# A change to a kernel

A Trainium2 kernel in raw Bass. Each change is traced through the code before it is run; then its result is given, and at the end why.

## The inputs

From the reference program:

~~~python
D_MODEL = 1024
BATCH = 1
SEQ = 512
DEPTH = 1
CHUNK = 64
EPS = 1e-6
FFN_DIM = 2816
GLA_HEADS = 4
GLA_DK = D_MODEL // 2
GLA_DV = D_MODEL
GLA_HK = GLA_DK // GLA_HEADS
GLA_HV = GLA_DV // GLA_HEADS
GLA_GK_RANK = 16
GLA_GATE_NORM = 16.0
SSM_D_INNER = 2 * D_MODEL
SSM_HEADDIM = 64
SSM_HEADS = SSM_D_INNER // SSM_HEADDIM
SSM_GROUPS = 8
SSM_HPG = SSM_HEADS // SSM_GROUPS
SSM_DSTATE = 128
SSM_CONV = 4
SSM_CONV_DIM = SSM_D_INNER + 2 * SSM_GROUPS * SSM_DSTATE
ATT_HEADS = 16
ATT_HD = D_MODEL // ATT_HEADS
ATT_W = ATT_HEADS * ATT_HD
ATT_LEFT_CHUNKS = 8
ATT_MAX_REL = 256
N_BRANCH = 3
IN_SIZES = (GLA_DK, GLA_DK, GLA_DV, GLA_DV, GLA_GK_RANK, SSM_D_INNER, SSM_CONV_DIM, SSM_HEADS, ATT_W, ATT_W, ATT_W, N_BRANCH * D_MODEL)
N_IN = sum(IN_SIZES)
kernel_name = 'hybrid_gla_ssd_chunkattn_macaron'
F32 = jnp.float32
~~~

The reference program's inputs, by name, type and shape:

~~~text
x: float32 [1, 512, 1024]
ffn1_norm: float32 [1, 1024]
ffn1_w_gate: float32 [1, 1024, 2816]
ffn1_w_up: float32 [1, 1024, 2816]
ffn1_w_down: float32 [1, 2816, 1024]
mix_norm: float32 [1, 1024]
w_in: float32 [1, 1024, 15408]
gla_w_gk: float32 [1, 16, 512]
gla_b_gk: float32 [1, 512]
gla_norm: float32 [1, 256]
ssm_conv_w: float32 [1, 4, 4096]
ssm_conv_b: float32 [1, 4096]
ssm_dt_bias: float32 [1, 32]
ssm_A_log: float32 [1, 32]
ssm_D: float32 [1, 32]
ssm_norm: float32 [1, 2048]
attn_rel_bias: float32 [1, 513, 16]
gate_bias: float32 [1, 3072]
w_branch_gla: float32 [1, 1024, 1024]
w_branch_ssm: float32 [1, 2048, 1024]
w_branch_attn: float32 [1, 1024, 1024]
w_out: float32 [1, 1024, 1024]
ffn2_norm: float32 [1, 1024]
ffn2_w_gate: float32 [1, 1024, 2816]
ffn2_w_up: float32 [1, 1024, 2816]
ffn2_w_down: float32 [1, 2816, 1024]
final_norm: float32 [1024]
~~~

## The kernel

This version passes the check below. Parts that the changes do not touch are left out, as marked.

~~~python
from contextlib import ExitStack
import numpy as np
import concourse.bass as bass
from concourse import mybir
F32 = mybir.dt.float32
F32R = mybir.dt.float32r
ALU = mybir.AluOpType
ACT = mybir.ActivationFunctionType
P = 128
T = 512
D = 1024
KT = D // P
FFN = 2816
FT = FFN // P
TT = T // P
CH = 64
NCH = T // CH
HG = 4
NG = 8
HPG = 4
HS = NG * HPG
NQ = 4
# ... lines 23 to 27 left out
SLAB = 1024
RING = 3
# ... lines 30 to 34 left out
N_GLA = N_MERGE1 + 3 * KT
N_ATT = N_GLA + 6 * HG
N_MERGE2 = N_ATT + 6 * NQ
N_OUT = N_MERGE2 + 4 * KT
N_FFN2 = N_OUT + KT
N_DOWN2 = N_FFN2 + 2 * FT
N_SLABS = N_DOWN2 + 3 * KT
DOWN_K = ((0, 8), (8, 15), (15, 22))
W_SSM = 1
W_MERGE1 = W_SSM + 6 * NG
# ... lines 45 to 51 stand in the diff
NCST = C_DTB + HS
class At:
    def __init__(self, k, i=0, per=0):
        self.k, self.i, self.per = k, i, per
    def __add__(self, d):
        return At(self.k + d, self.i, self.per)
    @property
    def value(self):
        return self.k + self.per * self.i if self.per else self.k
    @property
    def slot(self):
        return self.k % RING
    @property
    def turn(self):
        return self.k // RING + ((self.per // RING) * self.i if self.per else 0)
    @property
    def free(self):
        return self.turn + 1
    @property
    def read(self):
        return self.turn + 2
# ... lines 73 to 95 left out
def after(name, r, j=0):
# ... lines 97 to 99 left out
def build(nc, a, out):
    ctx = ExitStack()
    with ctx:
# ... lines 103 to 105 left out
        UH = sb("UH", [P, KT, T], F32R)
        UL = sb("UL", [P, KT, T], F32R)
        RAW = sb("RAW", [P, RING, SLAB])
        WH = sb("WH", [P, RING, SLAB], F32R)
        WL = sb("WL", [P, RING, SLAB], F32R)
        cst = sb("cst", [P, NCST])
# ... lines 112 to 121 left out
        SC = sb("SC", [P, 24, HS])
# ... lines 123 to 125 left out
        minus_a = sb("minus_a", [P, HS])
# ... lines 127 to 143 left out
        XT = sb("XT", [P, 2, T], F32, w)
        BT = sb("BT", [P, T], F32, w)
        CT = sb("CT", [P, T], F32, w)
# ... lines 147 to 151 left out
        dtw = sb("dtw", [P, 6, P], F32, prep)
# ... lines 153 to 159 left out
        SS = sb("SS", [P, NCH, 256], F32, w)
# ... lines 161 to 166 left out
        GH = sb("GH", [P, KT, T], F32R, r)
        GL = sb("GL", [P, KT, T], F32R, r)
# ... lines 169 to 175 left out
        GO = sb("GO", [P, TT, 256], F32, w)
# ... lines 177 to 179 left out
        AH = sb("AH", [P, KT, T], F32R, r)
        AL = sb("AL", [P, KT, T], F32R, r)
# ... lines 182 to 194 left out
        AQ, AK = [None, None], [None, None]
# ... lines 196 to 210 left out
        MH = sb("MH", [P, KT, T], F32R, w)
        ML = sb("ML", [P, KT, T], F32R, w)
        w.close()
        r.close()
        G = ctx.enter_context(nc.psum_tensor("G", [P, 3, T], F32))
        I01 = ctx.enter_context(nc.psum_tensor("I01", [P, 2 * T], F32))
        I2 = ctx.enter_context(nc.psum_tensor("I2", [P, T], F32))
        I34 = ctx.enter_context(nc.psum_tensor("I34", [P, 2 * T], F32))
        sems = {}
        def sem(name):
            sems[name] = ctx.enter_context(nc.semaphore(name))
            return sems[name]
        slab_landed = [sem(f"slab_landed{s}") for s in range(RING)]
        split_hi, split_lo, slab_done = sem("split_hi"), sem("split_lo"), sem("slab_done")
        g_free = [sem(f"g_free{s}") for s in range(3)]
        gate_scaled, gate_ready, gate_rms, hid_ready, hh_ready, hl_ready = (
            sem("gate_scaled"), sem("gate_ready"), sem("gate_rms"), sem("hid_ready"), sem("hh_ready"), sem("hl_ready"))
        h_updated, squared, acc_updated = sem("h_updated"), sem("squared"), sem("acc_updated")
        acc_clear = sem("acc_clear")
        norm_sums, norm_var, norm_rstd, norm_diag, norm_bc = (
            sem("norm_sums"), sem("norm_var"), sem("norm_rstd"), sem("norm_diag"), sem("norm_bc"))
        ut_ready, uh_ready, ul_ready = sem("ut_ready"), sem("uh_ready"), sem("ul_ready")
        rms_ready, raw_read, raw_taps = sem("rms_ready"), sem("raw_read"), sem("raw_taps")
        x_landed = [sem(f"x_landed{s}") for s in range(KT // 2)]
        cst_landed, wgk_landed = sem("cst_landed"), sem("wgk_landed")
# ... lines 236 to 242 stand in the diff
        taps = sem("taps")
        for group in ROUND.values():
            for name in group:
                sem(name)
        def inc(ins, name):
            return ins.then_inc(sems[name], 1)
        HID0, GATE0, RES0 = 2, 1, 2
        def update(c):
            bank, k = c % 2, c // 2 % 2
# ... lines 252 to 257 stand in the diff
            sp.dma_start(cst[:], a["cst"]).then_inc(cst_landed, 16)
            slabs = a["slabs"]
            def load(n):
# ... lines 261 to 278 left out
        def _(pool):
            for name, k in ROUND["gpsimd"].items():
                pool.sem_inc(sems[name], k)
            step = [0]
            def link(ins):
                step[0] += 1
                ins.then_inc(consts, 1)
                pool.wait_ge(consts, step[0])
# ... lines 287 to 314 left out
            def ffn(f):
                def tile(ft, t):
                    pool.wait_ge(gate_ready, FT * f + ft + 1)
                    nc.gpsimd.tensor_tensor(hid[:, t, :], hid[:, t, :], rms[:], ALU.mult).then_inc(gate_rms, 1)
                tile(0, 0)
# ... lines 320 to 325 stand in the diff
            for m in range(KT):
# ... lines 327 to 332 stand in the diff
            nc.gpsimd.memset(RM[:], 1.0).then_inc(gk_pool, 1)
            pool.wait_ge(gk_pool, 1)
# ... lines 335 to 346 left out
        def _(pe):
            for name, k in ROUND["tensor"].items():
                pe.sem_inc(sems[name], k)
            mm = nc.tensor.matmul
            def need_slab(n):
                pe.wait_ge(split_lo, n.value + 1)
            def blocks(dst, n, k0, k1, RH, RL, begin, end):
                last_ins = None
                for which, (W, R) in enumerate(((WH, RH), (WH, RL), (WL, RH))):
                    for k in range(k0, k1):
                        last_ins = mm(dst, W[:, n.slot, (k - k0) * P:(k - k0 + 1) * P], R[:, k, :],
                                      start=begin and which == 0 and k == k0,
                                      stop=end and which == 2 and k == k1 - 1)
                return last_ins
# ... lines 361 to 378 stand in the diff
                        if ready is not None:
                            pe.wait_ge(ready, 8 * stage + k + 1)
                        ins = mm(dst, W[:, n.slot, k * P:(k + 1) * P], R[:, k, :],
                                 start=which == 0 and k == 0, stop=which == 2 and k == KT - 1)
                ins.then_inc(slab_done, 1)
            def fm_by_tile(dst, n, stage=None):
                need_slab(n)
                for k in range(KT):
                    if stage is not None:
                        pe.wait_ge(ul_ready, 8 * stage + k + 1)
                    for which, (W, R) in enumerate(((WH, UH), (WH, UL), (WL, UH))):
                        ins = mm(dst, W[:, n.slot, k * P:(k + 1) * P], R[:, k, :],
                                 start=which == 0 and k == 0, stop=which == 2 and k == KT - 1)
# ... lines 392 to 408 stand in the diff
            def bank_read(wn):
                pe.wait_ge(g_free[wn.slot], wn.read)
            def norm_total(k):
# ... lines 412 to 414 left out
                for j in range(TT):
                    ins = mm(I2[:, j:j + 1], acc[:, j * P:(j + 1) * P], ones[:, 0:1], start=True, stop=True)
# ... lines 417 to 448 left out
            def dt_turn():
                bank_read(At(0))
                for j in range(TT):
                    ins = nc.tensor.transpose(I01[:, j * 32:(j + 1) * 32], dtv[32:64, j * P:(j + 1) * P],
# ... lines 453 to 459 stand in the diff
                for c in range(NCH):
                    dst = I2[:, 32 * (c // 2):32 * (c // 2) + 32] if c % 2 else \
                        I01[:, T + 256 + 16 * c:T + 288 + 16 * c]
                    ins = mm(dst, ones[half(c), :], SC[half(c), c // 2, :], start=True, stop=True)
                ins.then_inc(dt_pe, 1)
# ... lines 465 to 512 left out
            def turn_back(src, dst, ready, g, done):
                pe.wait_ge(sems[ready], last(ready, g))
                for f in range(2):
                    for j in range(TT):
                        ins = nc.tensor.transpose(dst[:, f * T + j * P:f * T + (j + 1) * P],
                                                  src[:, j, f * P:(f + 1) * P], ident[:])
                inc(ins, done)
# ... lines 520 to 534 left out
            def output(n, wn, RH, RL):
                bank_free(wn)
                fm(G[:, wn.slot, :], n, RH, RL)
# ... lines 538 to 563 left out
            pe.wait_ge(dt_act, 6)
# ... lines 565 to 583 left out
            for hd in range(HG):
                dst = (I01[:, 0:T], I01[:, T:], I34[:, 0:T], I34[:, T:])[hd]
# ... lines 586 to 595 left out
            def gla_a(hd):
                pe.wait_ge(sems["gla_qh"], after("gla_qh", hd))
                bank_read(At(W_GLA + 6 * hd + 3))
                for c in range(NCH):
                    ins = mm(I2[half(c), (c // 2) * CH:(c // 2 + 1) * CH], KH[:, c * CH:(c + 1) * CH],
                             QH[:, c * CH:(c + 1) * CH], start=True, stop=True)
                inc(ins, "gla_a_done")
                pe.wait_ge(sems["gla_lo"], last("gla_lo", hd - 1))
                for j in range(TT):
                    ins = nc.tensor.transpose(I34[:, j * P:(j + 1) * P], KT_[:, j * P:(j + 1) * P], ident[:])
                inc(ins, "gla_kt_turned")
            def gla_u(hd):
                pe.wait_ge(sems["gla_kt_copied"], after("gla_kt_copied", hd))
                for s in range(2):
                    bank_read(At(W_GLA + 6 * hd + 1 + s))
                pe.wait_ge(sems["gla_o_ready"], last("gla_o_ready", hd - 1))
                for c in range(4):
                    ins = mm(update(c), KK[half(c), c // 2, :], GV[half(c), c // 2, :],
                             start=True, stop=True)
                inc(ins, "gla_u_done")
                for c in range(4, 7):
                    ins = mm(update(c), KK[half(c), c // 2, :], GV[half(c), c // 2, :],
                             start=True, stop=True)
                inc(ins, "gla_u_done")
            def gla_o(hd):
                pe.wait_ge(sems["gla_a_masked"], after("gla_a_masked", hd))
                pe.wait_ge(sems["gla_chain"], last("gla_chain", hd))
                pe.wait_ge(sems["gla_qt"], after("gla_qt", hd))
                for c in range(NCH):
                    j, s = c // 2, half(c)
                    dst = I01[s, j * 256:(j + 1) * 256]
                    mm(dst, GA[s, j, :], GV[s, j, :], start=True, stop=False)
                    ins = mm(dst, QT[:, c * CH:(c + 1) * CH], GS[:, c, :], start=False, stop=True)
                inc(ins, "gla_o_done")
# ... lines 630 to 636 left out
            def att_s(q, e):
# ... lines 638 to 644 left out
                for i in (3, 2, 0, 1):
                    dst = {3: I01[:, 0:512], 2: I01[:, 512:896], 0: I01[:, 896:1024], 1: I2[:, 0:256]}[i]
# ... lines 647 to 649 left out
            def att_turn(q, e):
# ... lines 651 to 658 left out
                for i in range(TT):
                    for b in range(i + 1):
                        col = PT_OFF[b] + (i - b) * P
                        dst = I34[:, col:col + P] if b != 2 else I2[:, 256 + (i - b) * P:256 + (i - b + 1) * P]
                        ins = nc.tensor.transpose(dst, PR[:, P_OFF[i] + b * P:P_OFF[i] + (b + 1) * P], ident[:])
                inc(ins, "att_turned")
            def att_pv(q, e):
                if e == 0:
                    for t in (4, 5):
                        bank_read(At(W_ATT + 6 * q + t))
                pe.wait_ge(sems["att_pt_a"], after("att_pt_a", q, e))
                pe.wait_ge(sems["att_pt_b"], after("att_pt_b", q, 2 * e + 1))
                for i in range(TT):
                    for b in range(i + 1):
                        col = PT_OFF[b] + (i - b) * P
# ... lines 674 to 731 stand in the diff
            norm_total(3)
            norm_spread(3)
        @block.scalar
        def _(act):
            for name, k in ROUND["scalar"].items():
# ... lines 737 to 742 stand in the diff
                if isinstance(n.value, int) and n.value >= N_SLABS:
                    return
                act.wait_ge(slab_landed[n.slot], 16 * n.turn + 16)
                if n.k >= RING:
                    act.wait_ge(slab_done, n.value - RING + 1)
                nc.scalar.copy(WH[:, n.slot, :], RAW[:, n.slot, :]).then_inc(split_hi, 1)
            def raw_hi(m, stage):
                k = (0, 1, None, 2)[stage]
                if k == 0:
                    act.wait_ge(x_landed[m // 2], 16)
                else:
                    act.wait_ge(h_updated, RES0 + 8 * (k - 1) + m + 1)
                A(UH[:, bass.ds(m, 1), :].rearrange("p a t -> p (a t)"), h[:, bass.ds(m, 1), :].rearrange("p a t -> p (a t)"),
                  ACT.Copy, scale=cst[:, bass.ds((C_N1, C_NM, C_N2)[k] + m, 1)]).then_inc(uh_ready, 1)
# ... lines 757 to 767 left out
            def ffn(f):
                n0, nd = (N_FFN1, N_DOWN1) if f == 0 else (N_FFN2, N_DOWN2)
                act.preload_act_table_set("silu_and_others")
                def tile(ft, n, t):
# ... lines 772 to 775 left out
                    if not isinstance(ft, int):
                        hi(n + 3)
# ... lines 778 to 780 left out
                    hi(n + 4)
                tile(0, At(n0), 0)
                with act.Fori(0, FT // 3) as i:
# ... lines 784 to 794 stand in the diff
                        down(2 * i + t, At(nd + 3 * t, i, 6), t)
                for m in (KT - 2, KT - 1):
                    down(m, At(nd + 3 * m), m % 2)
            def dt_exp():
                act.wait_ge(dt_dve, DT_ABS)
                A(dtw[:, 2, :], dtw[:, 1, :], ACT.Exp, scale=-1.0).then_inc(dt_act, 1)
                A(minus_a[:], cst[:, C_ALOG:C_ALOG + HS], ACT.Exp).then_inc(dt_act, 1)
            def decay_exps():
                act.wait_ge(dt_pe, 2)
                flat = SC[:].rearrange("p r h -> p (r h)")
                A(flat[:, 12 * HS:16 * HS], I01[:, T:T + 128], ACT.Exp).then_inc(dt_act, 1)
                A(flat[:, 8 * HS:12 * HS], I01[:, T + 128:T + 256], ACT.Exp).then_inc(dt_act, 1)
                for odd, src in enumerate((I01[:, T + 256:T + 384], I2[:, 0:128])):
                    A(SC[:, 16 + odd:24:2, :], src.rearrange("p (c h) -> p c h", h=HS), ACT.Exp).then_inc(dt_act, 1)
# ... lines 809 to 872 left out
            for m in range(KT):
                act.wait_ge(ut_ready, m + 1)
                act.wait_ge(*((raw_read, m + 1) if m < KT - 1 else (slab_done, N_SSM + 2)))
                nc.scalar.copy(UH[:, m, :], ut[:, m % 2, :]).then_inc(uh_ready, 1)
# ... lines 877 to 932 left out
            def gla_proj(p, n, wn, inner):
                act.wait_ge(slab_done, n.value + 1)
                act.wait_ge(sems["gla_qt"], last("gla_qt", p - 1))
                nc.scalar.copy(QR[:], G[:, wn.slot, :]).then_inc(g_free[wn.slot], 1)
                hi(n + 3)
                if inner is not None:
                    act.wait_ge(sems["gla_kt_turned"], after("gla_kt_turned", inner))
# ... lines 940 to 943 left out
                for s in range(2):
                    nc.scalar.copy(GV[:, 2 * s:2 * s + 2, :].rearrange("p j c -> p (j c)"),
                                   G[:, (wn + 1 + s).slot, :]).then_inc(g_free[(wn + 1 + s).slot], 1)
# ... lines 947 to 972 left out
            def att_out(q, t, n, wn):
                act.wait_ge(slab_done, n.value + t + 1)
                par, kind, f = q % 2, t % 2, t // 2
                act.wait_ge(sems["att_pv"], last("att_pv", q - 2) if q >= 2 else PER["att_pv"])
                dst = (AQ, AK)[kind][par][:, f, :]
                if kind == 0:
                    ins = nc.scalar.mul(dst, G[:, (wn + t).slot, :], ATT_SCALE)
# ... lines 980 to 986 stand in the diff
                for s in range(2):
                    nc.scalar.copy(AV[:, 2 * s:2 * s + 2, :].rearrange("p j c -> p (j c)"),
                                   G[:, (wn + 4 + s).slot, :]).then_inc(g_free[(wn + 4 + s).slot], 1)
                hi(n + 7)
                hi(n + 8)
# ... lines 992 to 998 left out
            def att_pt(q, e):
                act.wait_ge(sems["att_turned"], after("att_turned", q, e))
                act.wait_ge(sems["att_pv"], after("att_pv", q, e - 1))
                inc(nc.scalar.copy(PT[:, 0:T], I34[:, 0:T]), "att_pt_a")
            hd = HG - 1
            n, wn = At(N_ATT), At(W_ATT)
            load_bias(0)
            load_bias(1)
# ... lines 1007 to 1031 stand in the diff
                    att_exp(q, e)
                    if 4 * q + e + 2 < 16:
# ... lines 1034 to 1055 stand in the diff
        @block.vector
        def _(dve):
            for name, k in ROUND["vector"].items():
# ... lines 1059 to 1066 left out
            def lo(n):
                if isinstance(n.value, int) and n.value >= N_SLABS:
                    return
                dve.wait_ge(split_hi, n.value + 1)
                V.tensor_tensor(WL[:, n.slot, :], RAW[:, n.slot, :], WH[:, n.slot, :].bitcast(F32),
                                ALU.subtract).then_inc(split_lo, 1)
            def accumulate(m, k, slot):
                dve.wait_ge(squared, 8 * k + m + 1)
                dve.wait_ge(acc_updated, RES0 + 8 * k + m)
                V.tensor_tensor(acc[:], acc[:], sq[:, slot, :], ALU.add).then_inc(acc_updated, 1)
# ... lines 1077 to 1079 left out
            def raw_lo(m, stage):
                dve.wait_ge(uh_ready, 8 * stage + m + 1)
                col = (C_N1, C_NM, None, C_N2)[stage]
                V.scalar_tensor_tensor(tile_of(UL, m), tile_of(h, m), cst[:, bass.ds(col + m, 1)],
                                       tile_of(UH, m).bitcast(F32), ALU.mult, ALU.subtract).then_inc(ul_ready, 1)
            def norm_rms(k):
                dve.wait_ge(norm_sums, k + 1)
                V.tensor_scalar(var4[:], I2[:, 0:TT], 1.0 / D, EPS, ALU.mult, ALU.add).then_inc(norm_var, 1)
# ... lines 1088 to 1090 left out
            def take_rms(k):
                dve.wait_ge(norm_bc, k + 1)
                V.tensor_copy(rms[:], I34[:, 0:T]).then_inc(rms_ready, 1)
                dve.wait_ge(rms_ready, k + 1)
            def residual(m, k, n, bank, scale):
                dve.wait_ge(slab_done, n.value + 1)
                V.scalar_tensor_tensor(tile_of(h, m), I01[:, bank * T:(bank + 1) * T], scale, tile_of(h, m),
                                       ALU.mult, ALU.add).then_inc(h_updated, 1)
            def ffn(f):
                n0, nd = (N_FFN1, N_DOWN1) if f == 0 else (N_FFN2, N_DOWN2)
                def tile(ft, n, t):
# ... lines 1102 to 1106 left out
                    V.tensor_tensor(hid[:, t, :], G[:, n.slot, :], rms[:], ALU.mult).then_inc(gate_scaled, 1)
# ... lines 1108 to 1116 left out
                    lo(n + 4)
                tile(0, At(n0), 0)
                with dve.Fori(0, FT // 3) as i:
                    for t in range(3):
                        tile(3 * i + t + 1, At(n0 + 2 * t + 2, i, 6), (t + 1) % 3)
# ... lines 1122 to 1175 stand in the diff
            def norm_mixer():
                def scaled(m):
                    if m >= 2:
                        dve.wait_ge(ul_ready, 16 + m - 1)
                    V.scalar_tensor_tensor(ut[:, m % 2, :], h[:, m, :], cst[:, C_NM + m:C_NM + m + 1], rms[:],
# ... lines 1181 to 1186 left out
                V.tensor_tensor(LR[:], G[0:16, 0, :], rms[0:16, :], ALU.mult).then_inc(lr_ready, 1)
                V.tensor_tensor(dtv[32:64, :], G[32:64, 0, :], rms[32:64, :], ALU.mult).then_inc(g_free[0], 1)
# ... lines 1189 to 1227 left out
            def conv_silu(p, t):
# ... lines 1229 to 1234 left out
                dst = (XT[:, 0, :], XT[:, 1, :], BT[:], CT[:])[t]
# ... lines 1236 to 1305 left out
            def take_output(wn, gate_wn, n, slot, nt):
                dve.wait_ge(g_free[gate_wn.slot], gate_wn.read)
                dve.wait_ge(slab_done, n.value + 1)
                dst = gate_th[:, slot, :] if nt is None else tile_of(merged, nt)
                V.scalar_tensor_tensor(dst, gate_th[:, slot, :], 1.0, G[:, wn.slot, :],
                                       ALU.add, ALU.mult).then_inc(g_free[wn.slot], 1)
            def merge2_part(nt, kind, n, wn, gate_wn):
                if kind in (1, 3):
                    take_output(wn, gate_wn, n, kind // 2, None)
                    dve.wait_ge(g_free[wn.slot], wn.read)
                    if kind == 3:
# ... lines 1317 to 1327 stand in the diff
                merge2_part(nt, kind, At(N_MERGE2 + k), At(W_MERGE2 + k), At(W_MERGE2 + gate))
            clear_acc(0)
            dve.wait_ge(cst_landed, 16)
            V.tensor_scalar(half_gate_bias[:], cst[:, C_GATE:C_GATE + 3 * KT], 0.5, None,
                            ALU.mult).then_inc(half_bias, 1)
            lo(At(0))
# ... lines 1334 to 1343 left out
            def ssm_proj(p, n, wn, inner):
# ... lines 1345 to 1348 left out
                for t in range(4):
# ... lines 1350 to 1352 left out
                    if inner is not None or t >= 2:
                        lo(n + t + 3)
                    if inner is not None:
                        if t == 0:
                            ssm_x(inner)
                        if t == 1:
                            ssm_m(inner)
                            ssm_chain(inner)
# ... lines 1361 to 1368 stand in the diff
                    ssm_scale(inner)
                z_silu(p, wn + 4)
                lo(n + 7)
                lo(n + 8)
                if inner is not None:
                    evict_lo(I01, SH, SL, 2 * inner, ssm_norm_cols, "ssm_hi", inner, "ssm_lo")
# ... lines 1375 to 1399 left out
            for hd in range(HG):
                src = (I01[:, 0:T], I01[:, T:], I34[:, 0:T], I34[:, T:])[hd]
                V.tensor_scalar(BB[:, hd, :], src, cst[:, C_GB + hd:C_GB + hd + 1], None, ALU.add).then_inc(gk_dve, 1)
# ... lines 1403 to 1415 left out
            for hd in range(HG):
# ... lines 1417 to 1421 left out
                V.tensor_tensor_scan(BB[:, hd, :], RM[:], TB[:, hd % 2, :], 0.0, ALU.mult, ALU.add).then_inc(gk_dve, 1)
# ... lines 1423 to 1427 left out
            def gla_proj(p, n, wn, inner):
# ... lines 1429 to 1448 left out
                V.tensor_tensor(KT_[:], G[:, (wn + 3).slot, :], EX[:, 3, :], ALU.mult).then_inc(g_free[(wn + 3).slot], 1)
                lo(n + 6)
                dve.wait_ge(sems["gla_o_ready"], last("gla_o_ready", p - 1))
# ... lines 1452 to 1471 left out
            def gla_out(hd):
# ... lines 1473 to 1475 left out
                dve.wait_ge(sems["gla_turned"], last("gla_turned", hd - 1))
# ... lines 1477 to 1481 left out
            def att_score(q, e):
# ... lines 1483 to 1488 left out
                for k, i in enumerate((3, 2, 0, 1)):
                    src = {3: I01[:, 0:512], 2: I01[:, 512:896], 0: I01[:, 896:1024], 1: I2[:, 0:256]}[i]
                    o, wd = P_OFF[i], (i + 1) * P
                    inc(V.tensor_tensor_reduce(out=PR[:, o:o + wd], in0=src, in1=bias[:, s, T - wd:T], scale=1.0,
                                               scalar=-3.0e38, op0=ALU.add, op1=ALU.max,
                                               accum_out=mx[:, i:i + 1]), "att_scored")
                dve.wait_ge(sems["att_scored"], 16 * (q + 1) + 4 * e + 4)
                dve.wait_ge(sems["att_p"], after("att_p", q, e - 1))
                inc(V.tensor_scalar(ngm[:], mx[:], -1.0, None, ALU.mult), "att_neg")
            def att_rest(q, e):
                dve.wait_ge(sems["att_p"], after("att_p", q, e))
                dve.wait_ge(sems["att_o"], after("att_o", q, e - 1))
                inc(V.reciprocal(rc[:], rs[:]), "att_recip")
                dve.wait_ge(sems["att_turned"], after("att_turned", q, e))
                dve.wait_ge(sems["att_pv"], after("att_pv", q, e - 1))
                inc(V.tensor_copy(PT[:, T:2 * T], I34[:, T:2 * T]), "att_pt_b")
                inc(V.tensor_copy(PT[:, 2 * T:2 * T + 256], I2[:, 256:512]), "att_pt_b")
                dve.wait_ge(sems["att_recip"], after("att_recip", q, e))
                if e == 0:
                    dve.wait_ge(sems["att_o_turned"], last("att_o_turned", q - 1))
                dve.wait_ge(sems["att_pv"], after("att_pv", q, e))
                inc(V.tensor_tensor(AO[:, :, e * CH:(e + 1) * CH],
                                    I01[:, 0:256].rearrange("p (j c) -> p j c", c=CH), bc(rc[:], CH), ALU.mult),
                    "att_o")
            hd = HG - 1
            lo(At(N_ATT + 3))
            gla_a_chain(hd)
            lo(At(N_ATT + 4))
            lo(At(N_ATT + 5))
            gla_out(hd)
            lo(At(N_ATT + 6))
            evict_lo(I34, GH, GL, 2 * hd, gla_norm_cols, "gla_hi", hd, "gla_lo")
            lo(At(N_ATT + 7))
            lo(At(N_ATT + 8))
            for q in range(NQ):
# ... lines 1524 to 1534 stand in the diff
                else:
                    merge2_head(4)
                evict_lo(I34, AH, AL, 2 * q, (1.0, 1.0), "att_hi", q, "att_lo")
            for k in range(5, 8):
                merge2_head(k)
            with dve.Fori(0, 2) as i:
                for k in range(12):
                    wn = At(W_MERGE2 + 8 + k, i, 12)
# ... lines 1543 to 1551 stand in the diff
            dve.wait_ge(norm_bc, 4)
            for m in range(KT):
# ... lines 1554 to 1560 stand in the diff
MAX_REL = 256
def fm_slabs(w):
# ... lines 1563 to 1570 left out
    for c, (k0, k1) in enumerate(DOWN_K):
# ... lines 1572 to 1575 left out
def lay_out(i):
# ... lines 1577 to 1609 left out
    cst = np.zeros((P, NCST), np.float32)
# ... lines 1611 to 1645 left out
~~~

## The check

Each version is built for the chip and then run in the instruction-level simulator with its race detector on. The run must end, and the outputs must be finite and agree with the reference within bounds. A version can fail by a data race, a semaphore race, a deadlock, NaN or inf, wrong values, a read of memory that it has not written, or a refusal by the build. The simulator fills memory that was never written with NaN and refuses most reads of bytes that still belong to an earlier tile.

## Change 1, to the kernel above

~~~diff
--- before.py
+++ after.py
@@ -45,7 +45,7 @@
 W_GLA = W_MERGE1 + 2 * KT
 W_ATT = W_GLA + 6 * HG
 W_MERGE2 = W_ATT + 6 * NQ
-MERGE2_HEAD = ((0, 0), (0, 1), (0, 2), (1, 0), (1, 1), (0, 3), (1, 2), (1, 3))
+MERGE2_HEAD = ((0, 0), (0, 1), (0, 2), (1, 0), (1, 1), (1, 2), (0, 3), (1, 3))
 C_N1, C_NM, C_N2, C_NF, C_GN, C_GB, C_GATE, C_CONV, C_GRP = 0, 8, 16, 24, 32, 34, 38, 64, 224
 C_ALOG = C_GRP + 6 * NG
 C_DTB = C_ALOG + HS
@@ -236,7 +236,7 @@
         consts, half_bias, lr_ready = sem("consts"), sem("half_bias"), sem("lr_ready")
         m_sum, m_final, mh_ready, ml_ready = sem("m_sum"), sem("m_final"), sem("mh_ready"), sem("ml_ready")
         out_ready, stored = sem("out_ready"), sem("stored")
-        dt_act, dt_dve, dt_pe = sem("dt_act"), sem("dt_dve"), sem("dt_pe")
+        dt_act, dt_dve, dt_pe, dt_pool = sem("dt_act"), sem("dt_dve"), sem("dt_pe"), sem("dt_pool")
         gk_act, gk_dve, gk_pe, gk_pool = sem("gk_act"), sem("gk_dve"), sem("gk_pe"), sem("gk_pool")
         bias_landed = [sem(f"bias_landed{s}") for s in range(2)]
         bias_masked = sem("bias_masked")
@@ -252,6 +252,8 @@
             return (I01, I34)[c // 4][:, bank * T + k * 256:bank * T + (k + 1) * 256]
         def bc(ap, n):
             return ap.unsqueeze(len(ap.shape)).to_broadcast(list(ap.shape) + [n])
+        def over_tiles(ap):
+            return ap.unsqueeze(1).to_broadcast([P, TT, HS])
         block = ctx.enter_context(nc.Block())
         @block.sync
         def _(sp):
@@ -320,6 +322,30 @@
                 with pool.Fori(0, FT // 3) as i:
                     for t in range(3):
                         tile(3 * i + t + 1, (t + 1) % 3)
+            def dt_softplus():
+                step = [0]
+                def link(ins):
+                    step[0] += 1
+                    ins.then_inc(dt_pool, 1)
+                    pool.wait_ge(dt_pool, step[0])
+                g = nc.gpsimd
+                v, low, e, s, z2, z = (dtw[:, k, :] for k in range(6))
+                dt = SC[:, 4:8, :].rearrange("p j h -> p (j h)")
+                pool.wait_ge(dt_act, 1)
+                pool.wait_ge(dt_dve, 4)
+                link(g.tensor_tensor(z, e, z, ALU.mult))
+                link(g.tensor_tensor(z2, z, z, ALU.mult))
+                link(g.tensor_scalar(s, z2, 1.0 / 17, None, ALU.mult))
+                for odd in (15, 13, 11, 9, 7, 5, 3):
+                    link(g.scalar_tensor_tensor(s, s, 1.0 / odd, z2, ALU.add, ALU.mult))
+                link(g.scalar_tensor_tensor(s, s, 1.0, z, ALU.add, ALU.mult))
+                link(g.tensor_scalar(low, v, 0.0, None, ALU.max))
+                link(g.scalar_tensor_tensor(dt, s, 2.0, low, ALU.mult, ALU.add))
+                pool.wait_ge(dt_act, 2)
+                link(g.tensor_scalar(s, dt, -1.0, None, ALU.mult))
+                link(g.tensor_tensor(SC[:, 0:4, :], s.rearrange("p (j h) -> p j h", h=HS), over_tiles(minus_a[:]),
+                                     ALU.mult))
+                assert step[0] == DA_READY, step
             norm(0)
             ffn(0)
             norm(1)
@@ -327,6 +353,7 @@
                 pool.wait_ge(uh_ready, 16 + m + 1)
                 nc.gpsimd.tensor_tensor(UL[:, m, :], ut[:, m % 2, :], UH[:, m, :].bitcast(F32),
                                         ALU.subtract).then_inc(ul_ready, 1)
+            dt_softplus()
             with pool.Fori(0, NG) as i:
                 ssm(i)
             pool.wait_ge(sems["ssm_lo"], last("ssm_lo", NG - 1))
@@ -361,18 +388,20 @@
             def fm(dst, n, RH, RL):
                 need_slab(n)
                 blocks(dst, n, 0, KT, RH, RL, True, True).then_inc(slab_done, 1)
-            def fm_pass(dst, n, which):
-                if which == 0:
+            def fm_piece(dst, n, RH, RL, piece):
+                if piece == 0:
                     need_slab(n)
-                W, R = ((WH, UH), (WH, UL), (WL, UH))[which]
-                for k in range(KT):
-                    ins = mm(dst, W[:, n.slot, k * P:(k + 1) * P], R[:, k, :],
-                             start=which == 0 and k == 0, stop=which == 2 and k == KT - 1)
-                if which == 2:
+                which, k0 = piece // 2, piece % 2 * 4
+                W, R = ((WH, RH), (WH, RL), (WL, RH))[which]
+                for k in range(k0, k0 + 4):
+                    ins = mm(dst, W[:, n.slot, k * P:(k + 1) * P], R[:, k, :], start=piece == 0 and k == 0,
+                             stop=piece == 5 and k == KT - 1)
+                if piece == 5:
                     ins.then_inc(slab_done, 1)
-            def fm_fresh(dst, n, stage):
+            def fm_fresh(dst, n, stage, source=(UH, UL, uh_ready, ul_ready)):
+                RH, RL, hi_ready, lo_ready = source
                 pe.wait_ge(split_hi, n.value + 1)
-                for which, (W, R, ready) in enumerate(((WH, UH, uh_ready), (WH, UL, ul_ready), (WL, UH, None))):
+                for which, (W, R, ready) in enumerate(((WH, RH, hi_ready), (WH, RL, lo_ready), (WL, RH, None))):
                     if which == 2:
                         need_slab(n)
                     for k in range(KT):
@@ -392,17 +421,18 @@
                     if stage is None and k < KT - 1:
                         ins.then_inc(raw_read, 1)
                 ins.then_inc(slab_done, 1)
-            def tm_tile(n, wn, j):
-                if j == 0:
+            def tm_tile(n, wn, j, thirds=range(3)):
+                if j == 0 and thirds[0] == 0:
                     need_slab(n)
                     need_slab(n + 1)
                 dst = G[:, (wn + j // 2).slot, (j % 2) * 256:(j % 2 + 1) * 256]
-                for which, (U, W) in enumerate(((UH, WH), (UL, WH), (UH, WL))):
+                for which in thirds:
+                    U, W = ((UH, WH), (UL, WH), (UH, WL))[which]
                     for k in range(KT):
                         ins = mm(dst, U[:, k, j * P:(j + 1) * P],
                                  W[:, (n + k // 4).slot, (k % 4) * 256:(k % 4 + 1) * 256],
                                  start=which == 0 and k == 0, stop=which == 2 and k == KT - 1)
-                if j == TT - 1:
+                if j == TT - 1 and which == 2:
                     ins.then_inc(slab_done, 2)
             def bank_free(wn):
                 pe.wait_ge(g_free[wn.slot], wn.free)
@@ -453,7 +483,7 @@
                                               ident[32:64, 32:64])
                 ins.then_inc(dt_pe, 1)
             def dt_sums():
-                pe.wait_ge(dt_dve, DA_READY)
+                pe.wait_ge(dt_pool, DA_READY)
                 da = SC[:, 0:4, :].rearrange("p j h -> p (j h)")
                 mm(I01[:, T:T + 128], upto_t[:], da, start=True, stop=True)
                 mm(I01[:, T + 128:T + 256], after_s[:], da, start=True, stop=True)
@@ -674,58 +704,55 @@
                         ins = mm(I01[:, i * CH:(i + 1) * CH], PT[:, col:col + P], AV[:, b, e * CH:(e + 1) * CH],
                                  start=b == 0, stop=b == i)
                 inc(ins, "att_pv")
-            def att_part(q, k):
-                n, wn = At(N_ATT + 6 * q), At(W_ATT + 6 * q)
-                if k < 12:
-                    t, which = k // 3, k % 3
-                    if which == 0:
-                        bank_free(wn + t)
-                    fm_pass(G[:, (wn + t).slot, :], n + t, which)
-                else:
-                    if k == 12:
-                        bank_free(wn + 4)
-                        bank_free(wn + 5)
-                    tm_tile(n + 4, wn + 4, k - 12)
+            PIECES = 36
+            def att_pieces(q, begin, end):
+                for k in range(begin, end):
+                    if q == NQ:
+                        merge2_piece(k)
+                    elif k < 24:
+                        n, wn = At(N_ATT + 6 * q + k // 6), At(W_ATT + 6 * q + k // 6)
+                        if k % 6 == 0:
+                            bank_free(wn)
+                        fm_piece(G[:, wn.slot, :], n, UH, UL, k % 6)
+                    else:
+                        n, wn = At(N_ATT + 6 * q + 4), At(W_ATT + 6 * q + 4)
+                        if k == 24:
+                            bank_free(wn)
+                            bank_free(wn + 1)
+                        j, third = divmod(k - 24, 3)
+                        tm_tile(n, wn, j, (third,))
             hd = HG - 1
-            for k in range(16):
-                att_part(0, k)
-                if k == 2:
-                    gla_a(hd)
-                if k == 4:
-                    gla_u(hd)
-                if k == 8:
-                    gla_o(hd)
-                if k == 13:
-                    turn_back(GO, I34, "gla_o_ready", hd, "gla_turned")
-            def merge2_part(nt, kind, n, wn):
-                output(n, wn, *((UH, UL), (GH, GL), (UH, UL), (AH, AL))[kind])
-            def merge2_head(k):
-                merge2_part(*MERGE2_HEAD[k], At(N_MERGE2 + k), At(W_MERGE2 + k))
+            for begin, end, then in (
+                    (0, 6, lambda: gla_a(hd)), (6, 10, lambda: gla_u(hd)), (10, 18, lambda: gla_o(hd)),
+                    (18, 28, lambda: turn_back(GO, I34, "gla_o_ready", hd, "gla_turned"))):
+                att_pieces(0, begin, end)
+                then()
+            att_pieces(0, 28, PIECES)
+            BRANCH = ((UH, UL), (GH, GL), (UH, UL), (AH, AL))
+            def merge2_part(kind, n, wn):
+                output(n, wn, *BRANCH[kind])
+            def merge2_piece(k):
+                kind, n, wn = MERGE2_HEAD[k // 6][1], At(N_MERGE2 + k // 6), At(W_MERGE2 + k // 6)
+                if k % 6 == 0:
+                    bank_free(wn)
+                fm_piece(G[:, wn.slot, :], n, *BRANCH[kind], k % 6)
             for q in range(NQ):
-                more = q + 1 < NQ
                 for e in range(4):
                     att_s(q, e)
-                    if more:
-                        att_part(q + 1, 4 * e)
-                        att_part(q + 1, 4 * e + 1)
-                        att_part(q + 1, 4 * e + 2)
-                    else:
-                        merge2_head(e)
+                    att_pieces(q + 1, 9 * e, 9 * e + 6)
                     att_turn(q, e)
-                    if more:
-                        att_part(q + 1, 4 * e + 3)
+                    att_pieces(q + 1, 9 * e + 6, 9 * e + 8)
                     att_pv(q, e)
-                if not more:
-                    merge2_head(4)
+                    att_pieces(q + 1, 9 * e + 8, 9 * e + 9)
                 turn_back(AO, I34, "att_o", q, "att_o_turned")
             pe.wait_ge(sems["att_lo"], last("att_lo", NQ - 1))
-            for k in range(5, 8):
-                merge2_head(k)
+            for k in (6, 7):
+                merge2_part(MERGE2_HEAD[k][1], At(N_MERGE2 + k), At(W_MERGE2 + k))
             with pe.Fori(0, 2) as i:
                 for k in range(12):
-                    merge2_part(None, k % 4, At(N_MERGE2 + 8 + k, i, 12), At(W_MERGE2 + 8 + k, i, 12))
-            pe.wait_ge(ml_ready, KT)
-            for m in range(KT):
+                    merge2_part(k % 4, At(N_MERGE2 + 8 + k, i, 12), At(W_MERGE2 + 8 + k, i, 12))
+            fm_fresh(I01[:, 0:T], At(N_OUT), 0, (MH, ML, mh_ready, ml_ready))
+            for m in range(1, KT):
                 pe.wait_ge(h_updated, 8 + m + 1)
                 fm(I01[:, (m % 2) * T:(m % 2 + 1) * T], At(N_OUT + m), MH, ML)
             ffn(1)
@@ -737,6 +764,7 @@
                 act.sem_inc(sems[name], k)
             for bank in range(3):
                 act.sem_inc(g_free[bank], 1)
+            act.preload_act_table_set("silu_and_others")
             act.wait_ge(cst_landed, 16)
             A = nc.scalar.activation
             def hi(n):
@@ -784,11 +812,12 @@
                     for t in range(3):
                         tile(3 * i + t + 1, At(n0 + 2 * t + 2, i, 6), (t + 1) % 3)
                 def down(m, n, t):
-                    for c in range(3):
-                        hi(n + 3 + c)
+                    hi(n + 3)
+                    hi(n + 4)
                     if f == 0:
                         act.wait_ge(acc_updated, 8 + m + 1)
                         raw_hi(m, 1)
+                    hi(n + 5)
                     square(m, 1 if f == 0 else 3, t, f == 1)
                 with act.Fori(0, KT // 2 - 1) as i:
                     for t in range(2):
@@ -980,7 +1009,6 @@
                 else:
                     ins = nc.scalar.copy(dst, G[:, (wn + t).slot, :])
                 ins.then_inc(g_free[(wn + t).slot], 1)
-                hi(n + t + 3)
             def att_v(q, n, wn):
                 act.wait_ge(slab_done, n.value + 6)
                 act.wait_ge(sems["att_pv"], last("att_pv", q - 1))
@@ -1007,25 +1035,28 @@
             att_out(0, 0, n, wn)
             act.wait_ge(sems["gla_kt_turned"], after("gla_kt_turned", hd))
             inc(nc.scalar.copy(KK[:].rearrange("p j c -> p (j c)"), I34[:, 0:T]), "gla_kt_copied")
+            hi(n + 3)
             att_out(0, 1, n, wn)
+            hi(n + 4)
             att_out(0, 2, n, wn)
+            hi(n + 5)
             gla_squares(hd)
             att_out(0, 3, n, wn)
+            hi(n + 6)
             evict_hi(I34, GH, 2 * hd, gla_norm_cols, "gla_turned", hd, "gla_hi")
             att_v(0, n, wn)
-            def merge2_part(nt, kind, n, wn):
+            def merge2_part(nt, kind, n, wn, ahead=True):
                 if kind in (0, 2):
                     if not isinstance(nt, int) or nt:
                         act.wait_ge(m_final if kind else m_sum, nt)
                     gate_tanh(wn, kind // 2, n, kind * KT + nt)
-                hi(n + 3)
                 if kind == 3:
                     act.wait_ge(m_final, nt + 1)
                     A(MH[:, bass.ds(nt, 1), :].rearrange("p a t -> p (a t)"),
                       merged[:, bass.ds(nt, 1), :].rearrange("p a t -> p (a t)"), ACT.Copy,
                       scale=0.5).then_inc(mh_ready, 1)
-            def merge2_head(k):
-                merge2_part(*MERGE2_HEAD[k], At(N_MERGE2 + k), At(W_MERGE2 + k))
+                if ahead:
+                    hi(n + 3)
             for q in range(NQ):
                 n, wn = At(N_ATT + 6 * (q + 1)), At(W_ATT + 6 * (q + 1))
                 for e in range(4):
@@ -1034,22 +1065,26 @@
                         load_bias(4 * q + e + 2)
                     if q + 1 < NQ:
                         att_out(q + 1, e, n, wn)
+                    att_pt(q, e)
+                    if q + 1 < NQ:
+                        hi(n + e + 3)
                     else:
-                        merge2_head(e)
-                    att_pt(q, e)
+                        merge2_part(*MERGE2_HEAD[e], At(N_MERGE2 + e), At(W_MERGE2 + e))
                 if q + 1 < NQ:
                     att_v(q + 1, n, wn)
                 else:
-                    merge2_head(4)
+                    merge2_part(*MERGE2_HEAD[4], At(N_MERGE2 + 4), At(W_MERGE2 + 4))
                 evict_hi(I34, AH, 2 * q, (1.0, 1.0), "att_o_turned", q, "att_hi")
-            for k in range(5, 8):
-                merge2_head(k)
+            hi(At(N_MERGE2 + 8))
+            merge2_part(*MERGE2_HEAD[6], At(N_MERGE2 + 6), None)
+            merge2_part(*MERGE2_HEAD[5], At(N_MERGE2 + 5), At(W_MERGE2 + 5), False)
+            merge2_part(*MERGE2_HEAD[7], At(N_MERGE2 + 7), None)
             with act.Fori(0, 2) as i:
                 for k in range(12):
                     merge2_part(3 * i + k // 4 + 2, k % 4, At(N_MERGE2 + 8 + k, i, 12), At(W_MERGE2 + 8 + k, i, 12))
             for m in range(KT):
+                raw_hi(m, 3)
                 hi(At(N_OUT + m + 3))
-                raw_hi(m, 3)
                 square(m, 2, m % 2)
             ffn(1)
             store()
@@ -1122,54 +1157,37 @@
                 k = 1 if f == 0 else 3
                 clear_acc(k)
                 def down(m, n, t):
-                    for c in range(3):
-                        lo(n + 3 + c)
+                    lo(n + 3)
+                    lo(n + 4)
                     residual(m, k, n + 2, t, 0.5)
                     if f == 0:
                         raw_lo(m, 1)
+                    lo(n + 5)
                     accumulate(m, k, t)
                 with dve.Fori(0, KT // 2 - 1) as i:
                     for t in range(2):
                         down(2 * i + t, At(nd + 3 * t, i, 6), t)
                 for m in (KT - 2, KT - 1):
                     down(m, At(nd + 3 * m), m % 2)
-            dt_step = [0]
-            def dt_link(ins):
-                dt_step[0] += 1
-                ins.then_inc(dt_dve, 1)
-                dve.wait_ge(dt_dve, dt_step[0])
-            r0, r1, r2, r3, r4, r5 = (dtw[:, s, :] for s in range(6))
-            dt_rows = SC[:, 4:8, :].rearrange("p j h -> p (j h)")
-            def over_tiles(ap):
-                return ap.unsqueeze(1).to_broadcast([P, TT, HS])
             def dt_logits():
+                v, size = dtw[:, 0, :], dtw[:, 1, :]
                 dve.wait_ge(dt_pe, 1)
-                dt_link(V.tensor_tensor(r0.rearrange("p (j h) -> p j h", h=HS),
-                                        I01[:, 0:128].rearrange("p (j h) -> p j h", h=HS),
-                                        over_tiles(cst[:, C_DTB:C_DTB + HS]), ALU.add))
-                dt_link(V.scalar_tensor_tensor(r1, r0, -1.0, r0, ALU.mult, ALU.max))
-                assert dt_step[0] == DT_ABS
-            def dt_softplus():
+                V.tensor_tensor(v.rearrange("p (j h) -> p j h", h=HS),
+                                I01[:, 0:128].rearrange("p (j h) -> p j h", h=HS),
+                                over_tiles(cst[:, C_DTB:C_DTB + HS]), ALU.add).then_inc(dt_dve, 1)
+                dve.wait_ge(dt_dve, 1)
+                V.scalar_tensor_tensor(size, v, -1.0, v, ALU.mult, ALU.max).then_inc(dt_dve, 1)
+            def dt_reciprocal():
                 dve.wait_ge(dt_act, 1)
-                dt_link(V.tensor_scalar(r3, r2, 2.0, None, ALU.add))
-                dt_link(V.reciprocal(r4, r3))
-                dt_link(V.tensor_tensor(r5, r2, r4, ALU.mult))
-                dt_link(V.tensor_tensor(r4, r5, r5, ALU.mult))
-                dt_link(V.tensor_scalar(r3, r4, 1.0 / 17, None, ALU.mult))
-                for odd in (15, 13, 11, 9, 7, 5, 3):
-                    dt_link(V.scalar_tensor_tensor(r3, r3, 1.0 / odd, r4, ALU.add, ALU.mult))
-                dt_link(V.scalar_tensor_tensor(r3, r3, 1.0, r5, ALU.add, ALU.mult))
-                dt_link(V.tensor_scalar(r1, r0, 0.0, None, ALU.max))
-                dt_link(V.scalar_tensor_tensor(dt_rows, r3, 2.0, r1, ALU.mult, ALU.add))
-                dve.wait_ge(dt_act, 2)
-                dt_link(V.scalar_tensor_tensor(SC[:, 0:4, :], SC[:, 4:8, :], -1.0, over_tiles(minus_a[:]),
-                                               ALU.mult, ALU.mult))
-                assert dt_step[0] == DA_READY, dt_step
+                V.tensor_scalar(dtw[:, 3, :], dtw[:, 2, :], 2.0, None, ALU.add).then_inc(dt_dve, 1)
+                dve.wait_ge(dt_dve, 3)
+                V.reciprocal(dtw[:, 5, :], dtw[:, 3, :]).then_inc(dt_dve, 1)
             def dt_to_end():
                 dve.wait_ge(dt_act, 6)
                 te = SC[:, 8:12, :].rearrange("p j h -> p (j h)")
-                dt_link(V.tensor_tensor(te, te, dt_rows, ALU.mult))
-                dt_link(V.memset(SS[:, 0, :], 0.0))
+                V.tensor_tensor(te, te, SC[:, 4:8, :].rearrange("p j h -> p (j h)"), ALU.mult).then_inc(dt_dve, 1)
+                V.memset(SS[:, 0, :], 0.0).then_inc(dt_dve, 1)
+                dve.wait_ge(dt_dve, 6)
             def raw_evict(t, n, wn):
                 dve.wait_ge(slab_done, n.value + 1)
                 V.tensor_tensor(XT[:, t, :], G[:, wn.slot, :], rms[:], ALU.mult).then_inc(g_free[wn.slot], 1)
@@ -1317,11 +1335,11 @@
                         dve.wait_ge(m_sum, nt + 1)
                     V.tensor_tensor(tile_of(merged, nt), tile_of(merged, nt), gate_th[:, kind // 2, :],
                                     ALU.add).then_inc(m_final if kind == 3 else m_sum, 1)
-                lo(n + 3)
                 if kind == 3:
                     dve.wait_ge(mh_ready, nt + 1)
                     V.scalar_tensor_tensor(tile_of(ML, nt), tile_of(merged, nt), 0.5, tile_of(MH, nt).bitcast(F32),
                                            ALU.mult, ALU.subtract).then_inc(ml_ready, 1)
+                lo(n + 3)
             def merge2_head(k):
                 nt, kind = MERGE2_HEAD[k]
                 gate = MERGE2_HEAD.index((nt, kind - kind % 2))
@@ -1361,8 +1379,8 @@
                         if t == 3:
                             ssm_y(inner)
                     conv_silu(p, t)
-                    if inner is None and t == 1:
-                        dt_softplus()
+                    if inner is None and t == 0:
+                        dt_reciprocal()
                 if inner is None:
                     dt_to_end()
                 else:
@@ -1524,11 +1542,11 @@
                 n = At(N_ATT + 6 * (q + 1))
                 for e in range(4):
                     att_score(q, e)
+                    att_rest(q, e)
                     if q + 1 < NQ:
                         lo(n + e + 3)
                     else:
                         merge2_head(e)
-                    att_rest(q, e)
                 if q + 1 < NQ:
                     lo(n + 7)
                     lo(n + 8)
@@ -1543,9 +1561,9 @@
                     merge2_part(3 * i + k // 4 + 2, k % 4, At(N_MERGE2 + 8 + k, i, 12), wn, wn + (-(k % 2)))
             clear_acc(2)
             for m in range(KT):
-                lo(At(N_OUT + m + 3))
                 residual(m, 2, At(N_OUT + m), m % 2, 1.0)
                 raw_lo(m, 3)
+                lo(At(N_OUT + m + 3))
                 accumulate(m, 2, m % 2)
             ffn(1)
             norm_rms(3)
@@ -1554,7 +1572,7 @@
                 V.scalar_tensor_tensor(h[:, m, :], h[:, m, :], cst[:, C_NF + m:C_NF + m + 1], I34[:, 0:T],
                                        ALU.mult, ALU.mult).then_inc(out_ready, 1)
 N_CONSTS = 10
-DT_ABS, DA_READY = 2, 18
+DT_ABS, DA_READY = 2, 15
 GK_EVICTED = 2 * HG
 P_OFF = {3: 0, 2: 512, 0: 896, 1: 1024}
 PT_OFF = {0: 0, 1: 512, 3: 896, 2: 1024}
~~~

### Trace

1. The hunks, in order.
- `MERGE2_HEAD`: entries 5 and 6 swapped to (1,2), (0,3).
- New semaphore `dt_pool` and helper `over_tiles`.
- Pool: new `dt_softplus` on `dtw` rows 0..5, `SC[:, 0:8]` and `minus_a`, placed before the SSM loop.
- PE: `fm_piece` (six pieces per slab), `fm_fresh` with a `source`, `tm_tile` with `thirds`; `dt_sums` waits on `dt_pool`.
- PE: 36 pieces per attention round instead of 16 parts, spread 9 per `e`. The merge head is also in pieces. The first out-projection uses `fm_fresh` on MH/ML.
- ACT: preload of a table set, `down` reordered, `hi` moved after `att_pt`, merge head order 6, 5, 7, and `raw_hi` before `hi`.
- DVE: `down` reordered, softplus cut to logits and reciprocal, `lo` moved after ML, `att_rest` moved before `lo`, out loop reordered.
- `DA_READY` is 15.

2. `dt_softplus` counts. Links: z, z2, s = 3; seven odds = 10; s = 11; low = 12; dt = 13; s = 14; SC = 15. That equals `DA_READY = 15`. DVE gives `dt_dve` 1, 2 in the logits, 3, 4 in the reciprocal, 5, 6 in `dt_to_end`. Pool waits for 4, DVE ends with a wait for 6. The counts agree.

3. Who writes the rows Pool reads? e is row 2, by ACT with `dt_act` 1. z is row 5, `V.reciprocal(dtw[:, 5, :], ...)`, with `dt_dve` 4. v is row 0, with `dt_dve` 1. Pool overwrites row 3 after the reciprocal has read it (4) and row 1 after the exp has read it (`dt_act` 1). `minus_a` comes under `dt_act` 2. Every operand is in SBUF, and each link is followed by a wait, as the Trainium skill's GPSIMD page asks where one core reads another's output. Whether the builder accepts `scalar_tensor_tensor` on Pool the Trainium skill does not say, and no printed line shows it refused.

4. Does `dt_to_end` read `SC[:, 4:8]` before Pool wrote it? It waits `dt_act` 6. The exps that bring `dt_act` to 3..6 wait `dt_pe` 2, and `dt_sums` waits `dt_pool` 15, while dt is written at link 13. The chain closes. `conv_silu(0, 0)` stands before `dt_reciprocal`; its waits are among the omitted lines, so a need for Pool's `ssm(0)` there cannot be checked.

5. `down` on ACT and DVE. With slab n the first of three, `hi(n+4)` needs slab n+1 done, and the residual needs slab n+2 done. PE needs no slab above n+2 for this. `hi(n+5)` needs slab n+2 done. No cycle.

6. Merge head in the last round (q = 3, pieces 0..35, slabs 0..5). Piece 18 (slab 3, e = 2) needs `lo(3)`, given by DVE head 0 after `att_rest(3, 0)`, and bank wn 0, read by ACT head 0. Piece 24 (slab 4, between `att_turn` and `att_pv` of e = 2) needs `lo(4)` from head 1 at e = 1. Piece 30 (e = 3) needs `lo(5)` from head 2 at e = 2. Each is given one `e` earlier, so this part runs if reached.

7. ACT order 6, 5, 7. Head 5 (1,2) rewrites `gate_th` slot 1, which (0,3) still reads. ACT waits `m_final` ≥ 1 for it, and DVE gives that in head 6. DVE's head 6 then needs `mh_ready` 1, which ACT gives before head 5. `hi` values go 8, 9, 10, then 11 from the loop. `hi(8)` needs slabs 0..5 done, and PE has them after piece 35. The order closes.

8. First out-projection. `fm_fresh` waits `mh_ready` and `ml_ready` k+1, reaching 8. The dropped wait `h_updated` ≥ 9 at m = 0 was already met in FFN 1, whose residuals bring it to 10. The I01 readers of attention are ordered by the `att_o` wait in `turn_back`. Closed.

9. Now the ordinary attention rounds, q = 0, preparing round 1. Let n = N_ATT + 6. PE per e: `att_s`, pieces 9e..9e+5, `att_turn`, pieces 9e+6 and 9e+7, `att_pv`, piece 9e+8.
- e = 0: 0..5 (slab n), 6, 7, then `att_pv(0, 0)`, then 8 (slab n+1).
- e = 1: 9..14, 15, 16, `att_pv(0, 1)`, 17. Slab n+2 is done with piece 17.
- e = 2: 18..23 (slab n+3), `att_turn(0, 2)`, 24, 25, `att_pv(0, 2)`, 26.

10. Piece 24 opens the token-major tile. `n` is N_ATT + 6·1 + 4, and `tm_tile(n, wn, 0, (0,))` meets `if j == 0 and thirds[0] == 0:`, so it runs `need_slab(n)` and `need_slab(n + 1)`. The second one is `pe.wait_ge(split_lo, n.value + 1)` for slab N_ATT + 11, the sixth slab of round 1. Who gives that lo? In DVE's loop `n = At(N_ATT + 6 * (q + 1))` is N_ATT + 6, and `lo(n + e + 3)` gives N_ATT + 9, + 10, + 11 at e = 0, 1, 2. The lo for N_ATT + 11 therefore belongs to e = 2. The loop's closing `lo(n + 7)` and `lo(n + 8)` belong to later slabs, and the lo values rise by one each, so no earlier call supplies it.

11. Where does e = 2's lo stand now? The new order is `att_score(q, e)`, `att_rest(q, e)`, `lo(n + e + 3)`. `att_rest(0, 2)` contains `dve.wait_ge(sems["att_pv"], after("att_pv", q, e))` before its product into AO. The same function waits `after("att_pv", q, e - 1)` for the previous one, so the `e` form asks for the current `att_pv(0, 2)`. It also reads that result from `I01[:, 0:256]`, so the wait is a real need.

12. PE issues `att_pv(0, 2)` after pieces 24 and 25. PE at piece 24 waits for `split_lo` of N_ATT + 11. DVE issues that lo after `att_rest(0, 2)`, which waits for `att_pv(0, 2)`. Can another part supply it? ACT's `hi(n + 5)` follows `att_pt(0, 2)`, which needs `att_turned(0, 2)` (already given) and `att_pv(0, 1)`. So hi arrives, but `split_lo` is incremented by DVE's `lo`. The cycle has two members, PE and DVE, and timing cannot open it.

13. Was this open before the change? The old PE opened this tile at part 12, at the start of e = 3, and the old DVE issued `lo` before `att_rest`. Now the pieces start it during e = 2, before `att_pv`, and `lo` follows `att_rest`.

14. Does the prologue (q = 0 prepared beside GLA) stop first? Piece 24 lies in (18, 28), after `gla_o(hd)`. DVE's `lo(N_ATT + 5)` follows `gla_a_chain` and precedes `gla_out(hd)`. ACT's `hi(n + 5)` follows `att_out(0, 2)`, with slab n+2 done at piece 17. Nothing printed there waits for a later piece, although the body of the chain is omitted.

15. Weighing. Steps 2 to 8 and 14 show no earlier fault in the printed lines; builder acceptance of the Pool operation and the omitted convolution waits stay small unknowns. The cycle of step 12 is certain on every schedule at q = 0, e = 2: PE holds at `need_slab(n + 1)` and DVE at the `att_pv` wait. The forecast is a deadlock.

Verdict before the run: it deadlocks (chance of passing: 3 in 100).

### Result

The version was refused by the build.

~~~text
ValueError: I-174: Engine Pool is invalid for TensorScalarPtr instruction. Must be DVE. A scalar_tensor_tensor runs only on the Vector engine (DVE), and the compiler refuses the program. Use nc.vector.scalar_tensor_tensor
  line 1660, in kernel: build(nc, aps, out)
  line 280, in build: @block.gpsimd
  line 356, in _: dt_softplus()
  line 340, in dt_softplus: link(g.scalar_tensor_tensor(s, s, 1.0 / odd, z2, ALU.add, ALU.mult))
~~~

## Trying a fix

The message says that `scalar_tensor_tensor` on Pool is refused. Its traceback names `s, s, 1.0 / odd, z2`, inside `dt_softplus`, which the change moved from `V` to `g = nc.gpsimd`. The two calls for `s, s, 1.0, z` and `dt, s, 2.0, low` carry the same slip. Pool needs a `tensor_scalar` followed by a `tensor_tensor`; the first `tensor_scalar` stands before the refused line and was not the one refused. Nine splits add nine links, so `DA_READY` becomes 15 + 9 = 24. Moving the series back to DVE would undo the change. Separately, the PE and DVE cycle of trace steps 10 to 12 is still there: putting `lo(n + e + 3)` before `att_rest(q, e)` while a further attention round is prepared opens it. The merge head can keep its new place.

~~~diff
--- before.py
+++ after.py
@@ -338,8 +338,11 @@
                 link(g.tensor_scalar(s, z2, 1.0 / 17, None, ALU.mult))
                 for odd in (15, 13, 11, 9, 7, 5, 3):
-                    link(g.scalar_tensor_tensor(s, s, 1.0 / odd, z2, ALU.add, ALU.mult))
-                link(g.scalar_tensor_tensor(s, s, 1.0, z, ALU.add, ALU.mult))
+                    link(g.tensor_scalar(s, s, 1.0 / odd, None, ALU.add))
+                    link(g.tensor_tensor(s, s, z2, ALU.mult))
+                link(g.tensor_scalar(s, s, 1.0, None, ALU.add))
+                link(g.tensor_tensor(s, s, z, ALU.mult))
                 link(g.tensor_scalar(low, v, 0.0, None, ALU.max))
-                link(g.scalar_tensor_tensor(dt, s, 2.0, low, ALU.mult, ALU.add))
+                link(g.tensor_scalar(s, s, 2.0, None, ALU.mult))
+                link(g.tensor_tensor(dt, s, low, ALU.add))
                 pool.wait_ge(dt_act, 2)
                 link(g.tensor_scalar(s, dt, -1.0, None, ALU.mult))
@@ -1543,8 +1546,8 @@
                 for e in range(4):
                     att_score(q, e)
-                    att_rest(q, e)
                     if q + 1 < NQ:
                         lo(n + e + 3)
-                    else:
+                    att_rest(q, e)
+                    if q + 1 == NQ:
                         merge2_head(e)
                 if q + 1 < NQ:
@@ -1573,5 +1576,5 @@
                                        ALU.mult, ALU.mult).then_inc(out_ready, 1)
 N_CONSTS = 10
-DT_ABS, DA_READY = 2, 15
+DT_ABS, DA_READY = 2, 24
 GK_EVICTED = 2 * HG
 P_OFF = {3: 0, 2: 512, 0: 896, 1: 1024}
~~~

No `scalar_tensor_tensor` remains in the printed Pool code, and the links count 3 + 14 + 2 + 1 + 2 + 2 = 24. At e = 2 the lo needs only hi(n + 5), which ACT gives after `att_pt`, and that needs `att_turned` and the previous `att_pv`, both issued before piece 24. The cycle is gone. What remains is whether the omitted `conv_silu` waits for Pool, and whether an omitted line uses `DA_READY` or a `dt_dve` count. A pass is likelier than not. Chance of passing: 77 in 100.

The patched version passed the check.

The run confirms the patched whole; the refusal is gone, and the patched version was not run on a chip. The patch cures the fault: Pool keeps the series, as 24 links. It gives up the later place of `lo(n + e + 3)` in the rounds with `q + 1 < NQ`. No run tested that hunk alone, so its need rests on the trace. `att_rest` could instead be split before its wait for the current `att_pv`, with `lo` between the halves.

## Why change 1 failed

The deciding rule comes from the build: a `scalar_tensor_tensor` runs only on the Vector engine, whatever its operands, shape or waits. Before the change the printed calls of this computation were issued through `V`, which protected them. The same arithmetic is accepted on Pool as `tensor_scalar` and `tensor_tensor`, and the link total has to follow the split, because the assert and the wait in `dt_sums` both use it.

On a chip. The build refuses this version, so no program exists and nothing reaches a chip.

The trace in hindsight. Step 3 went wrong. It reached the deciding instruction and took the absence of a printed refusal as leave to go on, and step 15 called the matter a small unknown. The forecast of step 15 therefore named the wrong failure: the build stopped the version before any wait could hold. The printed code gave a warning: in the lines shown, the old kernel used `scalar_tensor_tensor` only through `V`, while its printed Pool arithmetic was `tensor_tensor`. A move of a fused instruction to another engine had to be weighed first, since the build judges it before any semaphore is waited on.

The deadlock of steps 9 to 12 was not run, since the first version was never built and the patched version also moves the `lo`. The printed code supports it, and steps 10, 11 and 12 hold. The count of 15 in step 2 was right for the code as it stood. Step 6 has a small slip: "Each is given one `e` earlier" does not hold for piece 18, which PE issues at e = 2 while DVE head 0 gives its `lo` at e = 0, two earlier; its conclusion for the last round is not affected.

To carry over. When a computation moves from the Vector engine to Pool, check each instruction kind against what the build accepts there before tracing its semaphores; `scalar_tensor_tensor` must stay on DVE, while this build accepted the same arithmetic on Pool as `tensor_tensor` and `tensor_scalar`.
